# A change to a kernel

A Trainium2 kernel in raw Bass for eight cores. Each change is traced through the code before it is run; then its result is given, and at the end why.

## The inputs

From the reference program:

~~~python
D_MODEL = 1024
BATCH = 8
SEQ = 4096
DEPTH = 1
HEAD_DIM = 64
CONV_WIDTH = D_MODEL // 2
CONV_K = 3
LRU_WIDTH = D_MODEL
LRU_HEADS = LRU_WIDTH // HEAD_DIM
LRU_CONV_K = 4
LRU_C = 8.0
MIX_WIDTH = CONV_WIDTH + LRU_WIDTH
IN_COLS = 3 * CONV_WIDTH + 2 * LRU_WIDTH
D_FF = 4 * D_MODEL
EPS = 1e-6
def setup_inputs(seed: int = 0) -> dict:
    key = jax.random.key(seed)
    ks = jax.random.split(key, 20)
    L = DEPTH
    nrm = jax.random.normal
    x = nrm(ks[0], (BATCH, SEQ, D_MODEL), jnp.float32)
    norm_mix_g = 1.0 + 0.02 * nrm(ks[1], (L, D_MODEL), jnp.float32)
    w_in = nrm(ks[2], (L, D_MODEL, IN_COLS), jnp.float32) * D_MODEL ** -0.5
    conv_w = nrm(ks[3], (L, CONV_K, CONV_WIDTH), jnp.float32) * CONV_K ** -0.5
    rnn_conv_w = nrm(ks[4], (L, LRU_CONV_K, LRU_WIDTH), jnp.float32) * LRU_CONV_K ** -0.5
    rnn_conv_b = 0.01 * nrm(ks[5], (L, LRU_WIDTH), jnp.float32)
    w_a = nrm(ks[6], (L, LRU_HEADS, HEAD_DIM, HEAD_DIM), jnp.float32) * HEAD_DIM ** -0.5
    b_a = 0.01 * nrm(ks[7], (L, LRU_WIDTH), jnp.float32)
    w_x = nrm(ks[8], (L, LRU_HEADS, HEAD_DIM, HEAD_DIM), jnp.float32) * HEAD_DIM ** -0.5
    b_x = 0.01 * nrm(ks[9], (L, LRU_WIDTH), jnp.float32)
    a_c = jax.random.uniform(ks[10], (L, LRU_WIDTH), jnp.float32, 0.9, 0.999)
    s = a_c ** (1.0 / LRU_C)
    lru_lambda = jnp.log(s) - jnp.log1p(-s)
    g_norm_conv = 1.0 + 0.02 * nrm(ks[11], (L, CONV_WIDTH), jnp.float32)
    g_norm_rnn = 1.0 + 0.02 * nrm(ks[12], (L, LRU_WIDTH), jnp.float32)
    w_out = nrm(ks[13], (L, MIX_WIDTH, D_MODEL), jnp.float32) * MIX_WIDTH ** -0.5
    norm_mlp_g = 1.0 + 0.02 * nrm(ks[14], (L, D_MODEL), jnp.float32)
    w_mlp_in = nrm(ks[15], (L, D_MODEL, D_FF), jnp.float32) * D_MODEL ** -0.5
    w_mlp_out = nrm(ks[16], (L, D_FF, D_MODEL), jnp.float32) * D_FF ** -0.5
    final_norm_g = 1.0 + 0.02 * nrm(ks[17], (D_MODEL,), jnp.float32)
    return {"x": x, "norm_mix_g": norm_mix_g, "w_in": w_in, "conv_w": conv_w,
            "rnn_conv_w": rnn_conv_w, "rnn_conv_b": rnn_conv_b,
            "w_a": w_a, "b_a": b_a, "w_x": w_x, "b_x": b_x,
            "lru_lambda": lru_lambda, "g_norm_conv": g_norm_conv,
            "g_norm_rnn": g_norm_rnn, "w_out": w_out, "norm_mlp_g": norm_mlp_g,
            "w_mlp_in": w_mlp_in, "w_mlp_out": w_mlp_out,
            "final_norm_g": final_norm_g}
~~~

## The kernel

This version passes the check below. Parts that the changes do not touch are left out, as marked.

~~~python
import contextlib
import numpy as np
import concourse.bass as bass
import concourse.mybir as mybir
from concourse.bass_utils import run_bass_kernel_spmd
F32 = mybir.dt.float32
BF16 = mybir.dt.bfloat16
AF = mybir.ActivationFunctionType
ALU = mybir.AluOpType
AX = mybir.AxisListType
SEQ = 4096
D = 1024
T = 512
NC = SEQ // T
# ... lines 15 to 17 left out
NXH, NACC, NTI, NSQ, NRT = 2, 3, 2, 2, 2
CONV12 = [(kind, i) for i in range(3) for kind in ("gc", "v", "gb")]
CONV12[8:] = [("gc", 3), ("gb", 2), ("v", 3), ("gb", 3)]
# ... lines 21 to 28 stand in the diff
PV_BA = 52
PV_BX = 60
PV_LAM = 68
PV_GC = 76
PV_GR = 80
PV_GMIX = 88
PV_GMLP = 96
PV_GFIN = 104
NPV = 112
# ... lines 38 to 44 stand in the diff
    for t in range(7):
        n = {1: 3, 4: 4}.get(t, 2)
        out += [("xr", t)] + n * W + [CONV12[t]] + (5 - n) * W
    out += [("xr", 7)] + W + [CONV12[7]] + W + [CONV12[8]] + W + CONV12[9:11] + 2 * W + CONV12[11:] + 8 * W
    for j in range(8):
        out += [("wo", j)] + W * (j < 4)
    out += 4 * W
# ... lines 52 to 57 stand in the diff
            if c > 0:
                units.append(("W", n))
            n += 1
        elif c < NC and (u[0] != "gel" or c + 1 < NC):
            units.append(u)
    return units
def program_order():
    ev = []
    def put(when, kind, c, i):
        ev.append((when, len(ev), kind, c, i))
    def gelu_unit(end, c, i):
        put(end - COST["gel"], "gel", c, i)
        put(end + 0.2, "gelu", c, i)
        if i % 4 == 3:
            put(end + 0.1, "ldM", c, i // 4)
    for m in range(4):
        put(-1.0, "ldX", 0, m)
    for k in range(8):
# ... lines 76 to 108 stand in the diff
                    put(end + 0.05, "relu", s, i)
                    put(end + 0.05, "z", s, i)
                else:
                    put(end + 0.05, "add", s, i)
# ... lines 113 to 115 left out
                if i % 16 in MLP_NEXT:
                    put(end + 0.1, "ldW", s, i)
                    for k in MLP_NEXT[i % 16]:
                        n = 4 * (i // 16) + k
                        if s == 0 and n < 16:
                            put(end + 9.0, "keepW", 0, n)
            elif kind == "gel":
                gelu_unit(end, c + 1, i)
            elif kind == "xr":
                put(end - 1.0, "pre", c, i)
                put(end + 0.2, "xh", c, i)
                put(end + 1.2, "his", c, i)
                put(end + 1.1, "taps", c, i)
# ... lines 129 to 134 stand in the diff
                put(u + 3.4, "ln2", c, i)
                put(u + 4.1, "st1", c, i)
# ... lines 137 to 142 stand in the diff
                if i == 7:
                    put(u + 12.7, "rsR", c, 0)
                    for j in range(8):
                        put(u + 15.1 + 0.8 * j, "ysR", c, j)
                    if c + 1 < NC:
                        for k in range(8):
                            put(end + 9.3 + 1.7 * k, "sqA", c + 1, k)
                            put(end + 11.5 + 1.7 * k, "ssA", c + 1, k)
                        put(end + 26.0, "rsA", c + 1, 0)
            elif kind == "gc":
# ... lines 153 to 158 left out
            elif kind == "gb":
# ... lines 160 to 166 left out
            elif kind == "wo":
                put(end - COST["wo"], "wo", c, i)
# ... lines 169 to 171 left out
                if c + 1 < NC:
# ... lines 173 to 178 left out
        base += length
        if s >= 0:
            put(base + 4.0, "rsF", s, 0)
            for k in range(8):
                put(base + 5.6 + 0.9 * k, "fin", s, k)
                if k % 2:
                    put(base + 6.6 + 0.9 * k, "store", s, k // 2)
# ... lines 186 to 192 stand in the diff
    return [(kind, c, i) for _, _, kind, c, i in ev]
PLAN = program_order()
SQUARES = {"sqA": "ssA", "sqB": "ssB", "sqF": "ssF", "sqR": "ssR"}
SQ_NO = {(SQUARES[kind], c, i): n for n, (kind, c, i) in enumerate(p for p in PLAN if p[0] in SQUARES)}
assert list(SQ_NO) == [p for p in PLAN if p[0] in SQUARES.values()]
def build():
    nc = bass.Bass("TRN2", target_bir_lowering=False)
    x_d = nc.dram_tensor("x", [NC, 128, 8, T], F32, kind="ExternalInput").ap()
    wf_d = nc.dram_tensor("wf", [NBLK, 128, 4096], F32, kind="ExternalInput").ap()
    bd_d = nc.dram_tensor("bd", [128, 2048], F32, kind="ExternalInput").ap()
    pv_d = nc.dram_tensor("pv", [128, NPV], F32, kind="ExternalInput").ap()
    y_d = nc.dram_tensor("y", [NC, 128, 8, T], F32, kind="ExternalOutput").ap()
    ws_d = nc.dram_tensor("ws", [NBLK, 128, 4096], BF16, kind="Internal").ap()
    with contextlib.ExitStack() as es:
        def sb(name, shape, dt):
            return es.enter_context(nc.sbuf_tensor("s_" + name, shape, dt))
        def sem(name):
            return es.enter_context(nc.semaphore(name))
        mring = [sb(f"mring{i}", [128, 4096], BF16) for i in range(NMIX)]
        fring = [sb(f"fring{i}", [128, 4096], BF16) for i in range(NMLP)]
        X = [sb(f"x{b}", [128, 8, T], F32) for b in range(3)]
        zb = sb("z", [128, 8, T], BF16)
        hTa = sb("hTa", [128, 8, T], BF16)
        hTb = sb("hTb", [128, 8, T], BF16)
        ybf = sb("ybf", [128, 12, T], BF16)
        gl = sb("gl", [128, 8, T], F32)
        yc = sb("yc", [128, 4, T], F32)
        xh_t = [sb(f"xh{i}", [128, 516], F32) for i in range(NXH)]
        acc_t = [sb(f"acc{i}", [128, T], F32) for i in range(NACC)]
        ti_t = [sb(f"ti{i}", [128, T], F32) for i in range(NTI)]
        tr_t = [sb(f"tr{i}", [128, T], F32) for i in range(NTI)]
        a_t = [sb(f"a{i}", [128, T], F32) for i in range(NTI)]
        cvh = sb("cvh", [128, 516], F32)
        xrb = [sb(f"xrb{i}", [128, T], BF16) for i in range(2)]
        sq = [sb(f"sq{i}", [128, T], BF16) for i in range(NSQ)]
        rt = [sb(f"rt{i}", [128, T], F32) for i in range(NRT)]
        rsR = sb("rsR", [128, T], F32)
        rsA = rsF = sb("rsAF", [128, T], F32)
        rsB = rsC = sb("rsBC", [128, T], F32)
        bda = sb("bda", [128, 8, 128], BF16)
        bdx = sb("bdx", [128, 8, 128], BF16)
        pv = sb("pv", [128, NPV], F32)
# ... lines 235 to 241 left out
        hstate = sb("hstate", [128, 8], F32)
        mean1024 = sb("mean1024", [128, 128], BF16)
        banks = [es.enter_context(nc.psum_tensor(f"bank{i}", [128, 512], F32)) for i in range(8)]
        bdst = gl[:, 0:4, :].rearrange("p a (b c) -> p (a b) c", c=128)
        d_pv, d_bd = sem("d_pv"), sem("d_bd")
        d_cast = [sem(f"d_cast{i}") for i in range(NBLK)]
        d_m1 = [sem(f"d_m1{i}") for i in range(10)]
        d_mr = [sem(f"d_mr{i}") for i in range(NMIX)]
        d_f1 = [sem(f"d_f1{i}") for i in range(NMLP)]
        d_fr = [sem(f"d_fr{i}") for i in range(NMLP)]
        d_x = [[sem(f"d_x{b}_{m}") for m in range(4)] for b in range(3)]
        d_y = [[sem(f"d_y{b}_{m}") for m in range(4)] for b in range(3)]
        g_set, v_set, a_set = sem("g_set"), sem("v_set"), sem("a_set")
        p_win, p_bd, p_ss, p_ssC, p_wo, p_W = sem("p_win"), sem("p_bd"), sem("p_ss"), sem("p_ssC"), sem("p_wo"), sem("p_W")
        a_sq, a_csq = sem("a_sq"), sem("a_csq")
        a_rsA, a_rsB, a_rsF, a_rsR, a_rsC = (sem("a_rs" + n) for n in "ABFRC")
        a_gel, a_xh, a_tap, a_xrb, a_lru = sem("a_gel"), sem("a_xh"), sem("a_tap"), sem("a_xrb"), sem("a_lru")
# ... lines 259 to 267 stand in the diff
            if n < 7:
                return fring[n - 3], d_m1[n], 16
            slot = (n - 7) % NMIX
            if n < 10:
                return mring[slot], d_m1[n], 16
            return mring[slot], d_mr[slot], 16 * ((n - 10) // NMIX + 1)
        def mlp_in(n):
            slot = n % NMLP
# ... lines 276 to 283 stand in the diff
                def load_mix(n):
                    if n < 10 * NC:
                        blk = n % 10
# ... lines 287 to 289 left out
                def load_mlp(n):
                    if n < 16 * NC:
# ... lines 292 to 304 left out
                    e.dma_start(out=ws_d[10 + n], in_=fring[slot][:]).then_inc(d_cast[10 + n], 16)
                e.dma_start(out=pv[:], in_=pv_d).then_inc(d_pv, 16)
                for kind, c, i in PLAN:
# ... lines 308 to 313 stand in the diff
                    elif kind == "ldM" and c > 0:
                        e.wait_ge(p_win, 28 * c + 4 * i + 4)
                        load_mix(10 * c + i + NMIX)
                    elif kind == "keepM":
# ... lines 318 to 330 left out
                    elif kind == "keepW":
                        keep_mlp(i)
                    elif kind == "store":
                        e.wait_ge(v_fin, 8 * c + 2 * i + 2)
                        e.dma_start(out=y_d[c][:, 2 * i:2 * i + 2, :], in_=X[c % 3][:, 2 * i:2 * i + 2, :]).then_inc(d_y[c % 3][i], 16)
                for b in range(3):
                    for m in range(4):
# ... lines 338 to 349 stand in the diff
                        e.wait_ge(v_cv, 4 * c + i + 1)
                    else:
                        e.wait_ge(v_cy, 4 * c + i + 1)
# ... lines 353 to 357 left out
                for kind, c, i in PLAN:
                    if kind == "ssA":
                        if i == 0 and c > 0:
                            e.wait_ge(a_lru, 9 * (8 * c - 1) + 2)
                        add_square(banks[3], kind, c, i)
                    elif kind == "ssB":
                        if i == 0:
                            e.wait_ge(a_rsR, 2 * c + 1)
                        add_square(banks[4], kind, c, i)
                    elif kind == "ssR":
                        if i == 0 and c > 0:
                            e.wait_ge(a_rsB, 2 * c - 1)
                        add_square(banks[4], kind, c, i)
                    elif kind == "ssF":
                        if i == 0:
                            e.wait_ge(a_rsC, 2 * min(c + 1, NC - 1) + 1)
                        add_square(banks[2], kind, c, i)
                    elif kind == "ssC":
                        e.wait_ge(a_lru, 9 * (8 * c + 7) + 1)
                        for k in range(4):
# ... lines 378 to 397 stand in the diff
                        e.wait_ge(a_xrb, J + 1)
                        if i > 0:
                            e.wait_ge(a_lru, 9 * J - 7)
                        else:
                            e.wait_ge(a_rsA, 2 * c + 1)
                            if c == 0:
                                e.wait_ge(v_set, 6)
# ... lines 405 to 408 left out
                        e.matmul(banks[2][:], lhsT=bda[:, i, :], rhs=xrb[i % 2][:], start=True, stop=True)
                        e.matmul(banks[3][:], lhsT=bdx[:, i, :], rhs=xrb[i % 2][:], start=True, stop=True).then_inc(p_bd, 1)
                    elif kind == "wo":
                        if i == 0:
                            for k in range(3):
# ... lines 414 to 420 stand in the diff
                            if i == 0 and k == 0:
                                e.wait_ge(v_ysC, 4 * c + 4)
                            elif i == 0 and k >= 4:
                                e.wait_ge(v_ysR, 8 * c + k - 3)
                            wv = mix_in(10 * c + 7 + k // 4)[0][:].rearrange("p (k c) -> p k c", k=4)
                            mm = e.matmul(banks[i % 2][:], lhsT=wv[:, k % 4, i * 128:(i + 1) * 128], rhs=ybf[:, k, :], start=(k == 0), stop=(k == 11))
                        mm.then_inc(p_wo, 1)
# ... lines 428 to 439 stand in the diff
                            if g % 4 == 0:
                                e.wait_ge(loaded, count)
                            if i == 0:
                                e.wait_ge(v_hnB, 8 * c + 8)
                            wv = fring[slot][:].rearrange("p (k c) -> p k c", k=8)
                            f0 = g % 4 * 128
                            for k in range(8):
                                mm = e.matmul(bank[:], lhsT=wv[:, k, f0:f0 + 128], rhs=hTb[:, k, :], start=(k == 0), stop=(k == 7))
                        else:
                            j = g - 8
                            if g == 8:
                                for k in (2, 3):
                                    slot, loaded, count = mlp_in(16 * c + 4 * q + k)
# ... lines 453 to 459 stand in the diff
                        mm.then_inc(p_W, 1)
            @block.scalar
            def _(e):
                def act(out, in_, func, **kw):
                    return e.activation(out=out, in_=in_, func=func, **kw)
                def square(kind, c, i, src):
                    n = SQ_NO[SQUARES[kind], c, i]
                    if n >= NSQ:
                        e.wait_ge(p_ss, n + 1 - NSQ)
                    act(sq[n % NSQ][:], src, AF.Square).then_inc(a_sq, 1)
                def rsqrt(rs, bank, done, c, scale=1.0):
                    act(rs[:], bank[:], AF.Ln, bias=EPS, scale=scale).then_inc(done, 1)
                    e.wait_ge(done, 2 * c + 1)
                    act(rs[:], rs[:], AF.Exp, scale=-0.5).then_inc(done, 1)
                e.wait_ge(d_pv, 16)
                act(tmp8[:], pv[:, PV_LAM:PV_LAM + 8], AF.Exp, scale=-1.0).then_inc(a_set, 1)
                e.wait_ge(a_set, 1)
                act(tmp8[:], tmp8[:], AF.Ln, bias=1.0).then_inc(a_set, 1)
                for kind, c, i in PLAN:
                    if kind == "sqA":
                        e.wait_ge(d_x[c % 3][i // 2], 16 * (c // 3 + 1))
                        square(kind, c, i, X[c % 3][:, i, :])
                    elif kind == "sqB":
                        e.wait_ge(v_wo, 8 * c + i + 1)
                        square(kind, c, i, X[c % 3][:, i, :])
                    elif kind == "sqF":
                        e.wait_ge(v_add, 32 * c + 24 + i + 1)
# ... lines 487 to 493 stand in the diff
                            e.wait_ge(p_wo, 8 * c)
                        act(ybf[:, i, :], yc[:, i, :], AF.Square).then_inc(a_csq, 1)
                    elif kind == "rsA":
                        e.wait_ge(p_ss, SQ_NO["ssA", c, 7] + 1)
                        if c >= 3:
                            e.wait_ge(v_fin, 8 * (c - 2))
                        elif c > 0:
                            e.wait_ge(v_hnA, 8 * c)
                        rsqrt(rsA, banks[3], a_rsA, c)
                    elif kind == "rsB":
                        e.wait_ge(p_ss, SQ_NO["ssB", c, 7] + 1)
                        e.wait_ge(v_ysC, 4 * c + 4)
                        rsqrt(rsB, banks[4], a_rsB, c)
                    elif kind == "rsF":
                        e.wait_ge(p_ss, SQ_NO["ssF", c, 7] + 1)
                        e.wait_ge(v_hnA, 8 * min(c + 3, NC))
                        if c > 0:
                            e.wait_ge(v_fin, 8 * c)
                        rsqrt(rsF, banks[2], a_rsF, c)
                    elif kind == "rsR":
                        e.wait_ge(p_ss, SQ_NO["ssR", c, 7] + 1)
                        if c > 0:
                            e.wait_ge(v_ysR, 8 * c)
                        rsqrt(rsR, banks[4], a_rsR, c)
                    elif kind == "rsC":
                        e.wait_ge(p_ssC, 4 * c + 4)
                        if c > 0:
# ... lines 521 to 551 stand in the diff
                        if J >= NTI:
                            e.wait_ge(v_st, 3 * (J - NTI) + 3)
                        act(tr_t[i % NTI][:], banks[2][:], AF.Exp, bias=nba[:, i:i + 1], scale=-1.0).then_inc(a_lru, 1)
                        act(ti_t[i % NTI][:], banks[3][:], AF.Exp, bias=nbx[:, i:i + 1], scale=-1.0).then_inc(a_lru, 1)
                    elif kind == "ln1":
                        J = 8 * c + i
                        tr, ti = tr_t[i % NTI][:], ti_t[i % NTI][:]
                        e.wait_ge(a_lru, 9 * J + 1)
                        act(tr, tr, AF.Ln, bias=1.0).then_inc(a_lru, 1)
                        e.wait_ge(a_lru, 9 * J + 2)
                        act(ti, ti, AF.Ln, bias=1.0).then_inc(a_lru, 1)
                    elif kind == "exp2":
                        J = 8 * c + i
                        tr = tr_t[i % NTI][:]
                        e.wait_ge(a_lru, 9 * J + 3)
                        act(tr, tr, AF.Exp, scale=-1.0).then_inc(a_lru, 1)
                        e.wait_ge(a_lru, 9 * J + 5)
                        act(a_t[i % NTI][:], tr, AF.Exp, scale=coef[:, i:i + 1]).then_inc(a_lru, 1)
                        act(tr, tr, AF.Exp, scale=coef2[:, i:i + 1]).then_inc(a_lru, 1)
                    elif kind == "ln2":
                        J = 8 * c + i
                        tr = tr_t[i % NTI][:]
                        e.wait_ge(a_lru, 9 * J + 7)
                        act(tr, tr, AF.Ln, bias=1.0, scale=-1.0).then_inc(a_lru, 1)
                    elif kind == "exp3":
                        J = 8 * c + i
                        ti = ti_t[i % NTI][:]
                        e.wait_ge(v_st, 3 * J + 1)
# ... lines 580 to 595 stand in the diff
                def stt(out, in0, scalar, in1, op0, op1):
                    return e.scalar_tensor_tensor(out=out, in0=in0, scalar=scalar, in1=in1, op0=op0, op1=op1)
                def times(out, in_, k):
                    return e.tensor_scalar(out=out, in0=in_, scalar1=k, scalar2=None, op0=ALU.mult)
                e.wait_ge(d_pv, 16)
                times(nba[:], pv[:, PV_BA:PV_BA + 8], -1.0).then_inc(v_set, 1)
                times(nbx[:], pv[:, PV_BX:PV_BX + 8], -1.0).then_inc(v_set, 1)
                e.wait_ge(a_set, 2)
                times(coef[:], tmp8[:], -8.0).then_inc(v_set, 1)
                times(coef2[:], tmp8[:], -16.0).then_inc(v_set, 1)
                e.wait_ge(d_bd, 16)
                for k, bd in enumerate((bda, bdx)):
                    e.tensor_copy(out=bd[:], in_=bdst[:, 8 * k:8 * k + 8, :]).then_inc(v_set, 1)
                for kind, c, i in PLAN:
                    xs = X[c % 3][:, i % 8, :]
                    if kind == "hnA":
                        e.wait_ge(a_rsA, 2 * c + 2)
# ... lines 613 to 622 stand in the diff
                                e.wait_ge(v_tap, 3 * J + n)
                            stt(acc, xh[:, k:k + T], pv[:, PV_RW + k * 8 + i:PV_RW + k * 8 + i + 1], acc, ALU.mult, ALU.add).then_inc(v_tap, 1)
                    elif kind == "st1":
                        J = 8 * c + i
                        ti = ti_t[i % NTI][:]
                        e.wait_ge(a_lru, 9 * J + 8)
# ... lines 629 to 635 stand in the diff
                        if c > 0:
                            e.wait_ge(g_hst, J - 7)
                        e.tensor_tensor_scan(out=acc, data0=a_t[i % NTI][:], data1=ti, initial=hstate[:, i:i + 1],
                                             op0=ALU.mult, op1=ALU.add).then_inc(v_st, 1)
                    elif kind == "ysR":
# ... lines 641 to 656 stand in the diff
                        cw = [pv[:, PV_CW + k * 4 + i:PV_CW + k * 4 + i + 1] for k in range(3)]
                        e.wait_ge(v_cv, I + 1)
                        e.wait_ge(g_prA, I + 1)
                        times(y, cvh[:, 2:514], cw[2]).then_inc(v_ct, 1)
                        e.wait_ge(v_ct, 3 * I + 1)
                        stt(y, cvh[:, 1:513], cw[1], y, ALU.mult, ALU.add).then_inc(v_ct, 1)
                        e.wait_ge(v_ct, 3 * I + 2)
# ... lines 664 to 673 stand in the diff
                            e.wait_ge(p_wo, 8 * c)
                        stt(ybf[:, i, :], yc[:, i, :], pv[:, PV_GC + i:PV_GC + i + 1], rsC[:], ALU.mult, ALU.mult).then_inc(v_ysC, 1)
                    elif kind == "woe":
                        e.wait_ge(p_wo, 8 * c + i + 1)
                        e.tensor_tensor(out=xs, in0=banks[i % 2][:], in1=xs, op=ALU.add).then_inc(v_wo, 1)
                    elif kind == "hnB":
                        e.wait_ge(a_rsB, 2 * c + 2)
# ... lines 681 to 692 stand in the diff
                        e.tensor_tensor(out=xs, in0=banks[5 + (64 * c + i) % 3][:], in1=xs, op=ALU.add).then_inc(v_add, 1)
                    elif kind == "fin":
                        e.wait_ge(a_rsF, 2 * c + 2)
                        stt(xs, xs, pv[:, PV_GFIN + i:PV_GFIN + i + 1], rsF[:], ALU.mult, ALU.mult).then_inc(v_fin, 1)
            @block.gpsimd
            def _(e):
# ... lines 699 to 710 stand in the diff
                        e.wait_ge(d_cast[10 + n - NMLP], 16)
                    slot = n % NMLP
# ... lines 713 to 719 stand in the diff
                e.memset(hstate[:], 0.0).then_inc(g_set, 1)
                e.wait_ge(g_set, 4)
                for kind, c, i in PLAN:
                    J, I = 8 * c + i, 4 * c + i
                    if kind == "pre":
# ... lines 725 to 728 left out
                        e.tensor_copy(out=xh_t[i % NXH][:, 0:3], in_=histB[:, i, :]).then_inc(g_pre, 1)
                    elif kind == "his":
                        e.wait_ge(a_xh, J + 1)
                        e.wait_ge(g_pre, J + 1)
                        e.tensor_copy(out=histB[:, i, :], in_=xh_t[i % NXH][:, 512:515]).then_inc(g_his, 1)
                    elif kind == "ldM" and c == 0:
# ... lines 735 to 738 left out
                    elif kind == "ldW" and c == 0:
                        for k in MLP_NEXT[i % 16]:
                            if 4 * (i // 16) + k < 16:
# ... lines 742 to 752 stand in the diff
                        if c > 0:
                            e.wait_ge(g_hsA, I - 3)
                        e.tensor_copy(out=cvh[:, 0:2], in_=histA[:, i, :]).then_inc(g_prA, 1)
                    elif kind == "hsA":
# ... lines 757 to 762 stand in the diff
    def cols(v):
        return np.ascontiguousarray(v.reshape(-1, 128).T)
# ... lines 765 to 770 left out
    pv = np.ascontiguousarray(np.concatenate(parts, axis=1).astype(np.float32))
    assert pv.shape == (128, NPV), pv.shape
    return pv
def _weight_blocks(w_in, w_out, w1, w2):
    blocks = []
    wv = w_in.reshape(8, 128, 28, 128).transpose(1, 0, 2, 3)
    for n in range(7):
        blocks.append(wv[:, :, ORDER28[4 * n:4 * n + 4], :].reshape(128, 4096))
    wv = w_out.reshape(3, 4, 128, 1024)
    for n in range(3):
        blocks.append(wv[n].transpose(1, 0, 2).reshape(128, 4096))
# ... lines 782 to 789 left out
def _block_diagonal(w_a, w_x):
    out = np.zeros((128, 2, 8, 128), np.float32)
    for i, w in enumerate((w_a, w_x)):
# ... lines 793 to 795 left out
def _by_channel(x):
    return np.ascontiguousarray(x.reshape(NC, T, 8, 128).transpose(0, 3, 2, 1))
def _by_token(y):
    return np.ascontiguousarray(y.transpose(0, 3, 2, 1)).reshape(SEQ, D)
def kernel(x, norm_mix_g, w_in, conv_w, rnn_conv_w, rnn_conv_b, w_a, b_a, w_x, b_x, lru_lambda,
# ... lines 801 to 803 left out
    pv = _pack_params(f(conv_w), f(rnn_conv_w), f(rnn_conv_b), f(b_a), f(b_x), f(lru_lambda),
                      f(g_norm_conv), f(g_norm_rnn), f(norm_mix_g), f(norm_mlp_g), f(final_norm_g))
    shared = {
        "wf": _weight_blocks(f(w_in)[0], f(w_out)[0], f(w_mlp_in)[0], f(w_mlp_out)[0]),
        "bd": _block_diagonal(f(w_a)[0], f(w_x)[0]), "pv": pv,
# ... lines 809 to 814 left out
~~~

## The check

Each version is built for the chip and then run in the instruction-level simulator with its race detector on. The run must end, and the outputs must be finite and agree with the reference within bounds. A version can fail by a data race, a semaphore race, a deadlock, NaN or inf, wrong values, a read of memory that it has not written, or a refusal by the build. The simulator fills memory that was never written with NaN and refuses most reads of bytes that still belong to an earlier tile. The race detector takes semaphore waits and drains, with what follows from them, as order. Queue order serves between TensorE's matmuls and transposes, except in the row-tile case below; on another engine it does not order a compute instruction's write after an earlier compute instruction's read, whatever the distance. It also counts as data races, when nothing orders them, two engines on one PSUM bank and 32-partition quadrant, reads included; two matmuls from different row tiles of one tiling mode into one bank and quadrant; and two Pool instructions in which different Q7 cores both read or both write the same 16 partitions, the cores being counted from each operand's start partition. A wait on an engine's compute instruction covers its earlier compute instructions. Most reads of SBUF or PSUM bytes last written under another tensor's name are refused, padding included.

## Change 1, to the kernel above

~~~diff
--- before.py
+++ after.py
@@ -21,8 +21,15 @@
 SEQ20 = [u for t in range(8) for u in (("xr", t), CONV12[t])] + CONV12[8:]
 COLUMN = {"xr": 12, "gc": 4, "v": 8, "gb": 0}
 ORDER28 = list(range(20, 28)) + [COLUMN[k] + i for k, i in SEQ20]
-POS = {**{("gel", j): j for j in range(8)}, **{k: 8 + n for n, k in enumerate(SEQ20)}}
+ORDER = [("gel", j) for j in range(8)] + SEQ20
+POS = {u: n for n, u in enumerate(ORDER)}
 POS_KINDS = ("gel", "xr", "gc", "v", "gb")
+FIRST = [("xr", 0), ("gc", 0), ("xr", 1), ("v", 0)] + ORDER[0:4] + [("xr", 2), ("gb", 0)] + ORDER[4:8]
+FIRST += [u for u in SEQ20 if u not in FIRST]
+FIRST_CASTS = (2, 0, 3, 1, 4, 5, 6)
+NTH = [{u: n for n, u in enumerate(FIRST)}] + [POS] * (NC - 1)
+USED = [1 + max(NTH[0][u] for u in ORDER[4 * b:4 * b + 4]) for b in range(7)]
+TURN = [(0, 1, 5, 6, 7)] + [(0, 1)] * (NC - 1)
 PV_CW = 0
 PV_RW = 12
 PV_RB = 44
@@ -38,7 +45,7 @@
 NBLK = 26
 MLP_NEXT = {3: (4,), 7: (5,), 15: (6, 7)}
 MLP_FREE = [16 * (n // 4) + (4, 8, 16, 16)[n % 4] for n in range(16)]
-COST = {"W": 1.73, "xr": 1.73, "gc": 1.73, "v": 1.73, "gb": 1.73, "gel": 1.73, "wo": 2.6}
+COST = {"W": 1.73, "xr": 1.73, "gc": 1.73, "v": 1.73, "gb": 1.73, "gel": 1.73, "gel0": 1.73, "wo": 2.6}
 def pe_units(c):
     W = [("W", 0)]
     out = []
@@ -52,6 +59,8 @@
     for j in range(8):
         out += [("gel", j)] + W
     assert out.count(W[0]) == 64
+    if c == 0:
+        out = [("gel0", i) if kind == "gel" else (kind, i) for kind, i in FIRST] + out[out.index(("wo", 0)):]
     units, n = [], 0
     for u in out:
         if u[0] == "W":
@@ -76,33 +85,40 @@
         put(0.8 * k, "sqA", 0, k)
         put(0.8 * k + 2.5, "ssA", 0, k)
         put(9.5 + 0.8 * k, "hnA", 0, k)
-        gelu_unit(18.0 + 1.8 * k, 0, k)
+        put(56.0 + 0.7 * k, "gelu", 0, k)
     put(9.0, "rsA", 0, 0)
     for n in range(7):
-        put(22.0 + 6.5 * n, "keepM", 0, n)
+        put(22.0 + 6.5 * n, "keepM", 0, FIRST_CASTS[n])
     for k in range(3):
         put(72.0 + 6.5 * k, "keepM", 0, 7 + k)
-    base = 35.0
+    base = 18.0
     for c in range(NC + 1):
         s = c - 1
         at = {}
         now = base
         for kind, i in pe_units(c):
             now += COST[kind]
-            if c == 0 and kind == "xr":
-                now += 5.5
+            if c == 0 and kind == "xr" and i >= 3:
+                now = max(now, at["xr", i - 1] + 8.0)
             elif c == 0 and kind == "wo" and i == 0:
-                now = at["xr", 7] + 36.0
+                now = at["xr", 7] + 30.0
             at[kind, i] = now
         length = now - base
+        if c == 0:
+            for b in range(7):
+                end = max(at["gel0" if kind == "gel" else kind, i] for kind, i in ORDER[4 * b:4 * b + 4])
+                put(end + 0.05, "ldM", 0, b)
+                if b >= 3:
+                    put(end + 14.0, "keepW", 0, b - 3)
         for (kind, i), end in at.items():
             if kind in POS_KINDS and kind != "gel":
                 put(end - COST[kind], kind, c, i)
                 pos = POS[kind, i]
-                if pos % 4 == 3:
+                if c > 0 and pos % 4 == 3:
                     put(end + 0.05, "ldM", c, pos // 4)
-                    if c == 0 and pos // 4 >= 3:
-                        put(end + 14.0, "keepW", 0, pos // 4 - 3)
+            if kind == "gel0":
+                put(end - COST[kind], "gel", 0, i)
+                put(end + 0.2, "gcp", 0, i)
             if kind == "W":
                 put(end - COST["W"], "W", s, i)
                 if i % 16 < 8:
@@ -129,6 +145,9 @@
                 put(end + 3.6, "xrb", c, i)
                 put(end + 5.6, "bd", c, i)
                 u = end + 8.1
+                if c == 0 and i:
+                    u = max(u, u0 + 7.8)
+                u0 = u
                 put(u + 0.05, "exp1", c, i)
                 put(u + 0.05, "ln1", c, i)
                 put(u + 1.8, "exp2", c, i)
@@ -137,6 +156,8 @@
                 put(u + 5.6, "exp3", c, i)
                 put(u + 5.4, "st2", c, i)
                 put(u + 9.6, "hst", c, i)
+                if c == 0:
+                    u = max(u, 54.0 + 1.3 * i)
                 put(u + 8.5, "y", c, i)
                 put(u + 10.3, "sqR", c, i)
                 put(u + 12.8, "ssR", c, i)
@@ -186,7 +207,7 @@
         for m in range(4):
             if c == 0:
                 put(45.0 + m, "ldX", 1, m)
-                put(base + 5.0 + m, "ldX", 2, m)
+                put(base - 24.0 + m, "ldX", 2, m)
             elif c + 2 < NC:
                 put(base + 20.0 + m, "ldX", c + 2, m)
     ev.sort()
@@ -259,9 +280,10 @@
         a_gc, a_rl = sem("a_gc"), sem("a_rl")
         v_hnA, v_hnB, v_tap, v_st = sem("v_hnA"), sem("v_hnB"), sem("v_tap"), sem("v_st")
         v_cv, v_ct, v_cy, v_ysR, v_ysC = sem("v_cv"), sem("v_ct"), sem("v_cy"), sem("v_ysR"), sem("v_ysC")
-        v_wo, v_z, v_add, v_fin = sem("v_wo"), sem("v_z"), sem("v_add"), sem("v_fin")
+        v_gcp, v_t0 = sem("v_gcp"), sem("v_t0")
+        v_wo, v_add, v_fin = sem("v_wo"), sem("v_add"), sem("v_fin")
         g_pre, g_his, g_hst, g_y = sem("g_pre"), sem("g_his"), sem("g_hst"), sem("g_y")
-        g_prA, g_hsA = sem("g_prA"), sem("g_hsA")
+        g_prA, g_hsA, g_z = sem("g_prA"), sem("g_hsA"), sem("g_z")
         def mix_in(n):
             if n < 3:
                 return mring[n], d_m1[n], 16
@@ -276,8 +298,14 @@
             if n < 16:
                 return slot, d_f1[slot], 16 * (n // NMLP + 1)
             return slot, d_fr[slot], 16 * len(range(16 + (slot - 16) % NMLP, n + 1, NMLP))
-        def ffn_no(s, i):
+        def relu_no(s, i):
             return 32 * s + 8 * (i // 16) + i % 8
+        def lru_tiles(c, i):
+            if c == 0:
+                return X[2][:, i, :], X[2][:, i, :]
+            return acc_t[(8 * c + i) % NACC][:], gl[:, i, :]
+        def win_bank(c, n):
+            return banks[TURN[c][n % len(TURN[c])]]
         with nc.Block() as block:
             @block.sync
             def _(e):
@@ -308,6 +336,8 @@
                     if kind == "ldX":
                         if c >= 3:
                             e.wait_ge(d_y[c % 3][i], 16 * (c // 3))
+                        if c == 2:
+                            e.wait_ge(v_ysR, 8)
                         e.dma_start(out=X[c % 3][:, 2 * i:2 * i + 2, :], in_=x_d[c][:, 2 * i:2 * i + 2, :]).then_inc(d_x[c % 3][i], 16)
                         if c == 0 and i == 3:
                             e.dma_start(out=bdst, in_=bd_d.rearrange("p (a c) -> p a c", c=128)).then_inc(d_bd, 16)
@@ -338,12 +368,16 @@
                         e.wait_ge(d_y[b][m], 16 * len(range(b, NC, 3)))
             @block.tensor
             def _(e):
-                def wait_taken_out(c, pos):
-                    kind, i = ("gel", pos) if pos < 8 else SEQ20[pos - 8]
-                    if kind == "gel":
+                def wait_taken_out(c, n):
+                    kind, i = (ORDER if c else FIRST)[n]
+                    if kind == "gel" and c == 0:
+                        e.wait_ge(v_gcp, i + 1)
+                    elif kind == "gel":
                         e.wait_ge(a_gel, 8 * c + i + 1)
+                    elif kind == "xr" and c == 0:
+                        e.wait_ge(a_xh, i + 1)
                     elif kind == "xr":
-                        e.wait_ge(a_tap, 8 * c + i + 1)
+                        e.wait_ge(a_tap, 8 * (c - 1) + i + 1)
                     elif kind == "gc":
                         e.wait_ge(a_gc, 4 * c + i + 1)
                     elif kind == "v":
@@ -378,20 +412,20 @@
                             e.wait_ge(a_csq, 4 * c + k + 1)
                             e.matmul(banks[2][:], lhsT=mean1024[:], rhs=ybf[:, k, :], start=(k == 0), stop=(k == 3)).then_inc(p_ssC, 1)
                     elif kind in POS_KINDS:
-                        pos = POS[kind, i]
+                        pos, n = POS[kind, i], NTH[c][kind, i]
                         tile, loaded, count = mix_in(10 * c + pos // 4)
-                        if pos % 4 == 0:
+                        if pos % 4 == 0 or c == 0:
                             e.wait_ge(loaded, count)
-                        if pos == 0:
+                        if n == 0:
                             e.wait_ge(v_hnA, 8 * c + 8)
-                        if pos >= 2:
-                            wait_taken_out(c, pos - 2)
+                        if n >= len(TURN[c]):
+                            wait_taken_out(c, n - len(TURN[c]))
                         elif c > 0:
-                            e.wait_ge(v_wo, 8 * (c - 1) + 7 + pos)
+                            e.wait_ge(v_wo, 8 * (c - 1) + 7 + n)
                         wv = tile[:].rearrange("p (k c) -> p k c", k=8)
                         k0 = pos % 4 * 128
                         for k in range(8):
-                            mm = e.matmul(banks[pos % 2][:], lhsT=wv[:, k, k0:k0 + 128], rhs=hTa[:, k, :], start=(k == 0), stop=(k == 7))
+                            mm = e.matmul(win_bank(c, n)[:], lhsT=wv[:, k, k0:k0 + 128], rhs=hTa[:, k, :], start=(k == 0), stop=(k == 7))
                         mm.then_inc(p_win, 1)
                     elif kind == "bd":
                         J = 8 * c + i
@@ -414,7 +448,7 @@
                                 _, loaded, count = mix_in(10 * c + 7 + k)
                                 e.wait_ge(loaded, count)
                         if i < 2:
-                            wait_taken_out(c, 26 + i)
+                            wait_taken_out(c, max(n for n in range(28) if TURN[c][n % len(TURN[c])] == i))
                         else:
                             e.wait_ge(v_wo, 8 * c + i - 1)
                         for k in range(12):
@@ -428,12 +462,14 @@
                     elif kind == "W":
                         q, g = i // 16, i % 16
                         u = 64 * c + i
-                        if u >= 3:
+                        if u < 3:
+                            wait_taken_out(0, max(n for n in range(28) if TURN[0][n % 5] == 5 + u))
+                        else:
                             s3, i3 = (u - 3) // 64, (u - 3) % 64
                             if i3 % 16 < 8:
-                                e.wait_ge(a_rl, ffn_no(s3, i3) + 1)
+                                e.wait_ge(a_rl, relu_no(s3, i3) + 1)
                             else:
-                                e.wait_ge(v_add, ffn_no(s3, i3) + 1)
+                                e.wait_ge(v_add, relu_no(s3, i3) + 1)
                         bank = banks[5 + u % 3]
                         if g < 8:
                             slot, loaded, count = mlp_in(16 * c + 4 * q + g // 4)
@@ -453,7 +489,7 @@
                                     e.wait_ge(loaded, count)
                             for f in range(8):
                                 if g == 8:
-                                    e.wait_ge(v_z, 32 * c + 8 * q + f + 1)
+                                    e.wait_ge(g_z, 32 * c + 8 * q + f + 1)
                                 slot = (16 * c + 4 * q + 2 + f // 4) % NMLP
                                 wv = fring[slot][:].rearrange("p (k c) -> p k c", k=4)
                                 mm = e.matmul(bank[:], lhsT=wv[:, f % 4, j * 128:(j + 1) * 128], rhs=zb[:, f, :], start=(f == 0), stop=(f == 7))
@@ -487,7 +523,7 @@
                         square(kind, c, i, X[c % 3][:, i, :])
                     elif kind == "sqR":
                         e.wait_ge(g_y, 8 * c + i + 1)
-                        square(kind, c, i, gl[:, i, :])
+                        square(kind, c, i, lru_tiles(c, i)[1])
                     elif kind == "csq":
                         e.wait_ge(v_cy, 4 * c + i + 1)
                         if c > 0:
@@ -521,31 +557,36 @@
                             e.wait_ge(v_hnB, 8 * c)
                         rsqrt(rsC, banks[2], a_rsC, c, scale=2.0)
                     elif kind == "gelu":
+                        if c == 0:
+                            e.wait_ge(v_gcp, i + 1)
+                            act(gl[:, i, :], gl[:, i, :], AF.Gelu_apprx_tanh).then_inc(a_gel, 1)
+                            continue
                         e.wait_ge(p_win, 28 * c + i + 1)
-                        if c > 0:
+                        if c == 1:
+                            e.wait_ge(g_y, i + 1)
+                        else:
                             e.wait_ge(v_ysR, 8 * (c - 1) + i + 1)
-                        elif i == 0:
-                            e.wait_ge(v_set, 6)
-                        act(gl[:, i, :], banks[i % 2][:], AF.Gelu_apprx_tanh).then_inc(a_gel, 1)
+                        act(gl[:, i, :], win_bank(c, i)[:], AF.Gelu_apprx_tanh).then_inc(a_gel, 1)
                     elif kind == "xh":
                         J = 8 * c + i
-                        pos = POS["xr", i]
-                        e.wait_ge(p_win, 28 * c + pos + 1)
+                        n = NTH[c]["xr", i]
+                        e.wait_ge(p_win, 28 * c + n + 1)
                         if J >= 2:
                             e.wait_ge(v_tap, 3 * (J - 1))
                             e.wait_ge(g_his, J - 1)
-                        act(xh_t[i % NXH][:, 3:515], banks[pos % 2][:], AF.Copy).then_inc(a_xh, 1)
-                        if J >= NACC:
-                            e.wait_ge(g_y, J - NACC + 1)
-                            e.wait_ge(g_hst, J - NACC + 1)
-                        act(acc_t[J % NACC][:], banks[pos % 2][:], AF.Identity, scale=pv[:, PV_RW + 24 + i:PV_RW + 25 + i],
-                            bias=pv[:, PV_RB + i:PV_RB + i + 1]).then_inc(a_tap, 1)
+                        act(xh_t[i % NXH][:, 3:515], win_bank(c, n)[:], AF.Copy).then_inc(a_xh, 1)
+                        if c > 0:
+                            if J >= 8 + NACC:
+                                e.wait_ge(g_y, J - NACC + 1)
+                                e.wait_ge(g_hst, J - NACC + 1)
+                            act(lru_tiles(c, i)[0], win_bank(c, n)[:], AF.Identity, scale=pv[:, PV_RW + 24 + i:PV_RW + 25 + i],
+                                bias=pv[:, PV_RB + i:PV_RB + i + 1]).then_inc(a_tap, 1)
                     elif kind == "xrb":
                         J = 8 * c + i
                         e.wait_ge(v_tap, 3 * J + 3)
                         if J >= 2:
                             e.wait_ge(p_bd, J - 1)
-                        act(xrb[i % 2][:], acc_t[J % NACC][:], AF.Copy).then_inc(a_xrb, 1)
+                        act(xrb[i % 2][:], lru_tiles(c, i)[0], AF.Copy).then_inc(a_xrb, 1)
                     elif kind == "exp1":
                         J = 8 * c + i
                         e.wait_ge(p_bd, J + 1)
@@ -580,16 +621,16 @@
                         act(ti, ti, AF.Exp).then_inc(a_lru, 1)
                     elif kind == "gcc":
                         I = 4 * c + i
-                        pos = POS["gc", i]
-                        e.wait_ge(p_win, 28 * c + pos + 1)
+                        n = NTH[c]["gc", i]
+                        e.wait_ge(p_win, 28 * c + n + 1)
                         if c > 0:
                             e.wait_ge(v_ysC, 4 * (c - 1) + i + 1)
-                        act(yc[:, i, :], banks[pos % 2][:], AF.Copy).then_inc(a_gc, 1)
+                        act(yc[:, i, :], win_bank(c, n)[:], AF.Copy).then_inc(a_gc, 1)
                     elif kind == "relu":
-                        n = ffn_no(c, i)
+                        n = relu_no(c, i)
                         e.wait_ge(p_W, 64 * c + i + 1)
                         if n >= NRT:
-                            e.wait_ge(v_z, n + 1 - NRT)
+                            e.wait_ge(g_z, n + 1 - NRT)
                         act(rt[n % NRT][:], banks[5 + (64 * c + i) % 3][:], AF.Relu).then_inc(a_rl, 1)
             @block.vector
             def _(e):
@@ -613,10 +654,20 @@
                         if c > 0 and i == 0:
                             e.wait_ge(p_win, 28 * c)
                         stt(hTa[:, i, :], xs, pv[:, PV_GMIX + i:PV_GMIX + i + 1], rsA[:], ALU.mult, ALU.mult).then_inc(v_hnA, 1)
+                    elif kind == "gcp":
+                        n = NTH[0]["gel", i]
+                        e.wait_ge(p_win, n + 1)
+                        e.tensor_copy(out=gl[:, i, :], in_=win_bank(0, n)[:]).then_inc(v_gcp, 1)
                     elif kind == "taps":
                         J = 8 * c + i
-                        xh, acc = xh_t[i % NXH], acc_t[J % NACC][:]
-                        e.wait_ge(a_tap, J + 1)
+                        xh, acc = xh_t[i % NXH], lru_tiles(c, i)[0]
+                        if c == 0:
+                            e.wait_ge(a_xh, i + 1)
+                            e.tensor_scalar(out=acc, in0=xh[:, 3:515], scalar1=pv[:, PV_RW + 24 + i:PV_RW + 25 + i],
+                                            scalar2=pv[:, PV_RB + i:PV_RB + i + 1], op0=ALU.mult, op1=ALU.add).then_inc(v_t0, 1)
+                            e.wait_ge(v_t0, i + 1)
+                        else:
+                            e.wait_ge(a_tap, 8 * (c - 1) + i + 1)
                         e.wait_ge(g_pre, J + 1)
                         for n, k in enumerate((2, 1, 0)):
                             if n:
@@ -629,7 +680,7 @@
                         stt(ti, tr_t[i % NTI][:], 0.5, ti, ALU.mult, ALU.subtract).then_inc(v_st, 1)
                     elif kind == "st2":
                         J = 8 * c + i
-                        ti, acc = ti_t[i % NTI][:], acc_t[J % NACC][:]
+                        ti, acc = ti_t[i % NTI][:], lru_tiles(c, i)[0]
                         e.wait_ge(a_lru, 9 * J + 9)
                         e.tensor_tensor(out=ti, in0=ti, in1=acc, op=ALU.mult).then_inc(v_st, 1)
                         e.wait_ge(v_st, 3 * J + 2)
@@ -641,16 +692,16 @@
                         e.wait_ge(a_rsR, 2 * c + 2)
                         if c > 0 and i == 0:
                             e.wait_ge(p_wo, 8 * c)
-                        stt(ybf[:, 4 + i, :], gl[:, i, :], pv[:, PV_GR + i:PV_GR + i + 1], rsR[:], ALU.mult, ALU.mult).then_inc(v_ysR, 1)
+                        stt(ybf[:, 4 + i, :], lru_tiles(c, i)[1], pv[:, PV_GR + i:PV_GR + i + 1], rsR[:], ALU.mult, ALU.mult).then_inc(v_ysR, 1)
                     elif kind == "cv":
                         I = 4 * c + i
-                        pos = POS["v", i]
-                        e.wait_ge(p_win, 28 * c + pos + 1)
+                        n = NTH[c]["v", i]
+                        e.wait_ge(p_win, 28 * c + n + 1)
                         e.wait_ge(a_gc, I + 1)
                         if I > 0:
                             e.wait_ge(g_hsA, I)
                             e.wait_ge(v_ct, 3 * I)
-                        e.tensor_tensor(out=cvh[:, 2:514], in0=banks[pos % 2][:], in1=yc[:, i, :], op=ALU.mult).then_inc(v_cv, 1)
+                        e.tensor_tensor(out=cvh[:, 2:514], in0=win_bank(c, n)[:], in1=yc[:, i, :], op=ALU.mult).then_inc(v_cv, 1)
                     elif kind == "ctap":
                         I = 4 * c + i
                         y = yc[:, i, :]
@@ -664,10 +715,10 @@
                         stt(y, cvh[:, 0:512], cw[0], y, ALU.mult, ALU.add).then_inc(v_ct, 1)
                     elif kind == "cy":
                         I = 4 * c + i
-                        pos = POS["gb", i]
-                        e.wait_ge(p_win, 28 * c + pos + 1)
+                        n = NTH[c]["gb", i]
+                        e.wait_ge(p_win, 28 * c + n + 1)
                         e.wait_ge(v_ct, 3 * I + 3)
-                        e.tensor_tensor(out=yc[:, i, :], in0=banks[pos % 2][:], in1=yc[:, i, :], op=ALU.mult).then_inc(v_cy, 1)
+                        e.tensor_tensor(out=yc[:, i, :], in0=win_bank(c, n)[:], in1=yc[:, i, :], op=ALU.mult).then_inc(v_cy, 1)
                     elif kind == "ysC":
                         e.wait_ge(a_rsC, 2 * c + 2)
                         if c > 0 and i == 0:
@@ -681,12 +732,8 @@
                         if c > 0 and i == 0:
                             e.wait_ge(p_W, 64 * (c - 1) + 56)
                         stt(hTb[:, i, :], xs, pv[:, PV_GMLP + i:PV_GMLP + i + 1], rsB[:], ALU.mult, ALU.mult).then_inc(v_hnB, 1)
-                    elif kind == "z":
-                        n = ffn_no(c, i)
-                        e.wait_ge(a_rl, n + 1)
-                        e.tensor_tensor(out=zb[:, i % 8, :], in0=rt[n % NRT][:], in1=rt[n % NRT][:], op=ALU.mult).then_inc(v_z, 1)
                     elif kind == "add":
-                        n = ffn_no(c, i)
+                        n = relu_no(c, i)
                         e.wait_ge(p_W, 64 * c + i + 1)
                         if i >= 16:
                             e.wait_ge(v_add, n - 7)
@@ -699,12 +746,12 @@
                 def first_mix(n):
                     tile, loaded, _ = mix_in(n)
                     if n >= 7:
-                        e.wait_ge(p_win, 4 * (n - 7) + 4)
+                        e.wait_ge(p_win, USED[n - 7])
                         e.wait_ge(d_cast[n - 7], 16)
                     e.dma_start(out=tile[:], in_=wf_d[n]).then_inc(loaded, 16)
                 def first_mlp(n):
                     if n < NMLP:
-                        e.wait_ge(p_win, 4 * (n + 3) + 4)
+                        e.wait_ge(p_win, USED[n + 3])
                         e.wait_ge(d_cast[n + 3], 16)
                     else:
                         e.wait_ge(p_W, MLP_FREE[n - NMLP])
@@ -713,7 +760,7 @@
                     e.dma_start(out=fring[slot][:], in_=wf_d[10 + n]).then_inc(d_f1[slot], 16)
                 e.memset(mean1024[:], 1.0 / 1024).then_inc(g_set, 1)
                 e.wait_ge(d_x[0][3], 16)
-                for n in range(7):
+                for n in FIRST_CASTS:
                     first_mix(n)
                 e.memset(histA[:], 0.0).then_inc(g_set, 1)
                 e.memset(histB[:], 0.0).then_inc(g_set, 1)
@@ -742,11 +789,14 @@
                                 first_mlp(4 * (i // 16) + k)
                     elif kind == "hst":
                         e.wait_ge(v_st, 3 * J + 3)
-                        e.tensor_copy(out=hstate[:, i:i + 1], in_=acc_t[J % NACC][:, T - 1:T]).then_inc(g_hst, 1)
+                        e.tensor_copy(out=hstate[:, i:i + 1], in_=lru_tiles(c, i)[0][:, T - 1:T]).then_inc(g_hst, 1)
                     elif kind == "y":
                         e.wait_ge(v_st, 3 * J + 3)
                         e.wait_ge(a_gel, J + 1)
-                        e.tensor_tensor(out=gl[:, i, :], in0=acc_t[J % NACC][:], in1=gl[:, i, :], op=ALU.mult).then_inc(g_y, 1)
+                        acc, product = lru_tiles(c, i)
+                        if c == 0:
+                            e.wait_ge(g_hst, i + 1)
+                        e.tensor_tensor(out=product, in0=acc, in1=gl[:, i, :], op=ALU.mult).then_inc(g_y, 1)
                     elif kind == "prA":
                         if I > 0:
                             e.wait_ge(v_ct, 3 * I)
@@ -757,6 +807,10 @@
                         e.wait_ge(v_cv, I + 1)
                         e.wait_ge(g_prA, I + 1)
                         e.tensor_copy(out=histA[:, i, :], in_=cvh[:, 512:514]).then_inc(g_hsA, 1)
+                    elif kind == "z":
+                        n = relu_no(c, i)
+                        e.wait_ge(a_rl, n + 1)
+                        e.tensor_tensor(out=zb[:, i % 8, :], in0=rt[n % NRT][:], in1=rt[n % NRT][:], op=ALU.mult).then_inc(g_z, 1)
     return nc
 def _pack_params(conv_w, rnn_conv_w, rnn_conv_b, b_a, b_x, lru_lambda, g_norm_conv, g_norm_rnn,
                  g_mix, g_mlp, g_fin):
~~~

### Trace

1. The hunks, in order.
- Constants: `ORDER`, `FIRST`, `NTH`, `USED`, `TURN`, `FIRST_CASTS` give chunk 0 its own unit order and five banks 0, 1, 5, 6, 7.
- `COST`, `pe_units`: chunk 0 uses `gel0` units.
- `program_order`: gelu of chunk 0 at 56.0 on, base 18.0, new xr spacing, ldM, keepW and `gcp` times, `u0` spacing, and a raised `u` before `y`; ldX 2 earlier.
- Semaphores: `v_gcp`, `v_t0`, `g_z` added, `v_z` removed; `lru_tiles`, `win_bank` added.
- Sync: ldX 2 waits on `v_ysR`.
- Tensor: `wait_taken_out`, projection banks, wo and W waits, `g_z`.
- Scalar: gelu in place for chunk 0, xh without the tap for c = 0, xrb, gcc, relu.
- Vector: `gcp`, the chunk 0 tap into X[2], st2, ysR, cv and cy banks; `z` removed.
- Pool: `USED` waits, cast order, hst, y (new `g_hst` wait for c = 0), z added.

2. Unit numbers. SEQ20 is xr0 gc0 xr1 v0 xr2 gb0 xr3 gc1 xr4 v1 xr5 gb1 xr6 gc2 xr7 v2 gc3 gb2 v3 gb3. FIRST puts xr0 at n = 0, gel0–3 at 4–7, xr2 at 8, gel4–7 at 10–13, xr3 at 14, and gb3 at 27. Blocks are fours of ORDER, so `USED` is 8, 14, 4, 16, 20, 24, 28. `p_win` rises once per unit in FIRST order, so `e.wait_ge(p_win, USED[n - 7])` covers every unit of the block being replaced. This closes.

3. Are the five banks handed over safely? Unit n ≥ 5 runs `wait_taken_out(c, n - len(TURN[c]))`, which names the last reader of its bank. Last users: bank 0 is n = 25 (gb2), bank 1 n = 26 (v3), bank 5 n = 27 (gb3), bank 6 n = 23 (v2), bank 7 n = 24 (gc3). The wo and W lines select these with `max(...)`. Chunk 1's n = 0 and 1 wait `v_wo` 7 and 8, matching wo6 on bank 0 and wo7 on bank 1. For xr in chunk 0 only the `a_xh` copy reads the bank, and the wait is on `a_xh`. Closed.

4. `bdst` is a view of `gl[:, 0:4, :]`, and the old gelu waited `v_set` 6. Does `gcp` overwrite it too early? `gcp` waits `p_win` n + 1, at least 5. Unit 0 waited `e.wait_ge(v_hnA, 8 * c + 8)`, and the Vector engine issues hnA after both `tensor_copy(out=bd[:], ...)`. A wait on an engine's compute instruction covers its earlier compute instructions, so the bdst reads precede the write through the tensor engine. Closed.

5. X[2] as chunk 0's accumulator. The first write is the vector `tensor_scalar` incrementing `v_t0`; the first tap waits `v_t0` i + 1. xrb waits `v_tap` 3J + 3, so it reads written bytes. st2's scan overwrites the tile only after `a_lru` 9J + 9, which follows bd and hence xrb. ldX 2 waits `v_ysR` 8, after the last reads. Operand legality: the Pool reads X[2] and gl, both SBUF, so the Trainium skill's ban on GPSIMD in PSUM ("PSUM — Partial Sum Buffer") is not touched.

6. The Pool's y writes `product`, which for c = 0 is the same X[2] tile that hst reads. The added guard is `if c == 0: e.wait_ge(g_hst, i + 1)`. Only hst increments `g_hst`, through `.then_inc(g_hst, 1)`, and hst is also a Pool instruction. So is hst(0, i) always before y(0, i) in PLAN?

7. Times of xr ends, from base 18.0 at 1.73 a unit:
- xr0: 19.73; xr1: 23.19; xr2 (nine units): 33.57.
- xr3 (fifteen units): 43.95, above 33.57 + 8 = 41.57.
- xr4: max(47.41, 51.95) = 51.95.
- xr5: 59.95; xr6: 67.95; xr7: 75.95.

8. `u = end + 8.1`, then `max(u, u0 + 7.8)`:
- i = 0: 27.83.
- i = 1: max(31.29, 35.63) = 35.63.
- i = 2: max(41.67, 43.43) = 43.43.
- i = 3: max(52.05, 51.23) = 52.05.
- i = 4: max(60.05, 59.85) = 60.05.
- i = 7: 84.05.

9. `put(u + 9.6, "hst", c, i)` comes before the raise `u = max(u, 54.0 + 1.3 * i)`, and `put(u + 8.5, "y", c, i)` after it.
- i = 0: hst 37.43; u becomes 54.0, y 62.5. hst is first.
- i = 3: hst 61.65; u becomes 57.9, y 66.4. hst is first.
- i = 4: hst 69.65; 54 + 5.2 = 59.2 is below 60.05, so u stays and y is at 68.55. y is first.
- i = 7: hst 93.65; 63.1 is below 84.05, y 92.55. y is first.

`ev.sort()` sorts on the time, so y(0, 4) stands ahead of hst(0, 4) in PLAN.

10. The Pool loop at y(0, 4): it waits `v_st` 15, `a_gel` 5, then `g_hst` 5. The hst entries issued by then are (0, 0) to (0, 3), at 37.43, 45.23, 53.03 and 61.65, so `g_hst` stops at 4. The fifth increment belongs to an instruction further down the same stream, which cannot be reached. No other engine increments `g_hst`; chunk 1's hst entries are later still. The wait can never be met on any schedule.

11. Does the old order explain itself? Before, y wrote gl rather than acc, and both were reads of acc, so y ahead of hst at 8.5 against 9.6 was harmless. The new in-place write made the guard necessary and made that order impossible for i ≥ 4.

12. Remaining places. `z` on the Pool keeps one increment per relu, and `g_z` takes over every printed `v_z` wait. relu waits `p_W`, after earlier zb reads on the in-order tensor queue. gelu of chunk 1 waits `g_y` i + 1 before overwriting gl. Lines 725–728 and 735–738 are left out, but they cannot add a `g_hst` increment for hst(0, 4) without a different instruction, and the printed hst branch is its only source.

13. Weighing: no earlier race was found in the bank rotation, gl reuse or X[2] reuse. The self-wait of the Pool at y(0, 4) is certain. Everything after it starves: ssR needs `g_y`, then rsR, ysR, wo and the stores. The forecast is a hang, with the Pool stopped at `g_hst` ≥ 5 while the semaphore holds 4.

Verdict before the run: it deadlocks (chance of passing: 2 in 100).

### Result

The version deadlocked.

~~~text
DeadlockException: Deadlock detected!
simulate(): machine quiescent with 5 timeline(s) still parked — deadlock:
  Core 0: PL waits for an instruction of its own.
  Core 0: PL is stuck at I-16401 (EventSemaphore, just before kernel.py:799): g_hst (Sem212) is 4 and must be >= 5. PL I-16407 (TensorCopy, kernel.py:792) would add 1, but comes 6 instructions after this wait, on the same engine; 59 more instructions would add to it.
  Core 0: DVE is stuck at I-13625 (EventSemaphore, just before kernel.py:638): a_lru (Sem193) is 52 and must be >= 53. ACT I-9871 (Activation, kernel.py:500) would add 1, but comes 4 instructions after I-9867, where ACT is stuck; 523 more instructions would add to it.
  Core 0: SP is stuck at I-80 (EventSemaphore, just before kernel.py:333): d_f12 (Sem143) is 0 and must be >= 16. PL I-16423 (DMACopy, kernel.py:760) would add 16, but comes 22 instructions after I-16401, where PL is stuck; 3 more instructions would add to it.
  Core 0: PE is stuck at I-1024 (EventSemaphore, just before kernel.py:390): a_sq (Sem182) is 12 and must be >= 13. ACT I-9869 (Activation, kernel.py:500) would add 1, but comes 2 instructions after I-9867, where ACT is stuck; 243 more instructions would add to it.
  Core 0: ACT is stuck at I-9867 (EventSemaphore, just before kernel.py:500): g_y (Sem213) is 4 and must be >= 5. PL I-16402 (TensorTensor, kernel.py:799) would add 1, but comes 1 instruction after I-16401, where PL is stuck; 59 more instructions would add to it.
~~~

## Why change 1 failed

Another version passed the same check. Against the failing version:

~~~diff
--- before.py
+++ after.py
@@ -137,7 +137,7 @@
                             put(end + 9.0, "keepW", 0, n)
             elif kind == "gel":
                 gelu_unit(end, c + 1, i)
-            elif kind == "xr":
+            elif kind == "xr" and c == 0:
                 put(end - 1.0, "pre", c, i)
                 put(end + 0.2, "xh", c, i)
                 put(end + 1.2, "his", c, i)
@@ -145,7 +145,7 @@
                 put(end + 3.6, "xrb", c, i)
                 put(end + 5.6, "bd", c, i)
                 u = end + 8.1
-                if c == 0 and i:
+                if i:
                     u = max(u, u0 + 7.8)
                 u0 = u
                 put(u + 0.05, "exp1", c, i)
@@ -156,8 +156,34 @@
                 put(u + 5.6, "exp3", c, i)
                 put(u + 5.4, "st2", c, i)
                 put(u + 9.6, "hst", c, i)
-                if c == 0:
-                    u = max(u, 54.0 + 1.3 * i)
+                u = max(u, 54.0 + 1.3 * i)
+                put(u + 9.7, "y", c, i)
+                put(u + 10.3, "sqR", c, i)
+                put(u + 12.8, "ssR", c, i)
+                if i == 7:
+                    put(u + 12.7, "rsR", c, 0)
+                    for j in range(8):
+                        put(u + 15.1 + 0.8 * j, "ysR", c, j)
+                    for k in range(8):
+                        put(u + 1.2 + 1.7 * k, "sqA", c + 1, k)
+                        put(u + 3.4 + 1.7 * k, "ssA", c + 1, k)
+                    put(u + 17.9, "rsA", c + 1, 0)
+            elif kind == "xr":
+                put(end - 1.0, "pre", c, i)
+                put(end + 0.2, "xh", c, i)
+                put(end + 1.2, "his", c, i)
+                put(end + 1.1, "taps", c, i)
+                put(end + 3.6, "xrb", c, i)
+                put(end + 5.6, "bd", c, i)
+                u = end + 8.1
+                put(u + 0.05, "exp1", c, i)
+                put(u + 0.05, "ln1", c, i)
+                put(u + 1.8, "exp2", c, i)
+                put(u + 3.4, "ln2", c, i)
+                put(u + 4.1, "st1", c, i)
+                put(u + 5.6, "exp3", c, i)
+                put(u + 5.4, "st2", c, i)
+                put(u + 9.6, "hst", c, i)
                 put(u + 8.5, "y", c, i)
                 put(u + 10.3, "sqR", c, i)
                 put(u + 12.8, "ssR", c, i)
~~~

The rule comes from the code and the message: an in-order engine cannot wait for an increment that only its own later instruction makes. For chunk 0 the change makes `y` overwrite the scan tile that `hst` copies from, and guards it with `e.wait_ge(g_hst, i + 1)`. Both run on Pool, in PLAN order.

`hst` is put at `u + 9.6`, before the raise `u = max(u, 54.0 + 1.3 * i)`; `y` is put at `u + 8.5` after it. At i = 3, u is 52.05 raised to 57.9, so hst is at 61.65 and y at 66.4. At i = 4, u is 60.05 and 59.2 does not raise it, so y at 68.55 precedes hst at 69.65. Pool therefore waits at I-16401 for `g_hst` 5 while it holds 4, and I-16407, six instructions later, would supply the fifth. ACT waits for `g_y` from I-16402; PE, DVE and SP park behind ACT or Pool.

Before the change, `y` wrote `gl` and had no such wait, so this order was harmless.

`put(u + 9.7, "y", c, i)` in the chunk 0 branch places y after hst for every i. This is a cure: the guard stays and becomes satisfiable. A chip would hang too: the Trainium skill's page on debugging hangs names unsatisfiable semaphore waits as a cause.

The trace in hindsight. The forecast was right. Steps 9 and 10 decided it: y(0, 4) at 68.55 against hst(0, 4) at 69.65, with `g_hst` at 4 and 5 needed, as the message reports. The recount of the unit numbers, the bank turns, the `USED` values and the six u values that step 8 lists agrees with the code. Step 12 rests partly on left-out Pool lines for the claim that no other instruction raises `g_hst`; the message settles it, since the next increment is I-16407 on the same engine and 59 more follow, which with the four done makes 64, one per hst. No second fault was named, and the passing version keeps the bank and tile handling that the trace closed.

To carry over. When a change adds a wait between two instructions of one in-order engine whose order comes from computed times, compute both times for every index, including those where a `max` stops raising one of them.
